# A change to a kernel

A Trainium2 kernel in Tile for eight cores. Each change is traced through the code before it is run; then its result is given, and at the end why.

## The reference

~~~python
import math
import jax
import jax.numpy as jnp
from jax import lax
import numpy as np
D_MODEL = 1024
BATCH = 1
SEQ = 512
DEPTH = 1
PLE_DIM = 256
POOL_WIDTH = D_MODEL // 2
POOL_GROUPS = 4
POOL_GROUP_DIM = POOL_WIDTH // POOL_GROUPS
POOL_WINDOWS = (2, 4, 8, 16)
SB_HEAD_DIM = 64
SB_HEADS = (D_MODEL // 2) // SB_HEAD_DIM
SB_WIDTH = SB_HEADS * SB_HEAD_DIM
Q_BLOCK = 128
N_BRANCHES = 2
OFF_Q = POOL_WIDTH
OFF_K = OFF_Q + SB_WIDTH
OFF_V = OFF_K + SB_WIDTH
OFF_GATE = OFF_V + SB_WIDTH
IN_WIDTH = OFF_GATE + N_BRANCHES * D_MODEL
N_GROUPS = 4
EXPERTS_PER_GROUP = 8
TOP_K_IN_GROUP = 2
D_EXPERT = D_MODEL // 2
LN_EPS = 1e-5
DEEPNORM_ALPHA = (2.0 * DEPTH) ** 0.25
DEEPNORM_BETA = (8.0 * DEPTH) ** -0.25
kernel_name = "hybrid_pool_stickbreak_hmoe_deepnorm"
def layer_norm(x, g, b):
    xf = x.astype(jnp.float32)
    mu = jnp.mean(xf, axis=-1, keepdims=True)
    var = jnp.mean(jnp.square(xf - mu), axis=-1, keepdims=True)
    y = (xf - mu) * lax.rsqrt(var + LN_EPS)
    return (y * g.astype(jnp.float32) + b.astype(jnp.float32)).astype(x.dtype)
def pool_mixer(u, w_pool, pool_scale):
    bsz, seq, _ = u.shape
    uf = u.astype(jnp.float32)
    csum = jnp.pad(jnp.cumsum(uf, axis=1), ((0, 0), (1, 0), (0, 0)))
    pos = jnp.arange(1, seq + 1, dtype=jnp.float32)
    outs = []
    for g, w in enumerate(POOL_WINDOWS):
        sl = slice(g * POOL_GROUP_DIM, (g + 1) * POOL_GROUP_DIM)
        cg = csum[..., sl]
        lo = jnp.pad(cg, ((0, 0), (w - 1, 0), (0, 0)))[:, :seq]
        cnt = jnp.minimum(pos, float(w))[None, :, None]
        outs.append((cg[:, 1:] - lo) / cnt - uf[..., sl])
    pooled = jnp.stack(outs, axis=2).astype(u.dtype)
    mixed = jnp.einsum('bsgc,gcd->bsgd', pooled, w_pool).reshape(bsz, seq, POOL_WIDTH)
    return mixed * pool_scale
def stick_breaking_attention(q, k, v):
    seq = q.shape[2]
    scale = 1.0 / math.sqrt(q.shape[-1])
    outs = []
    for qb in range(seq // Q_BLOCK):
        start = qb * Q_BLOCK
        end = start + Q_BLOCK
        qf = q[:, :, start:end].astype(jnp.float32)
        kf = k[:, :, :end].astype(jnp.float32)
        z = jnp.einsum('bhqd,bhkd->bhqk', qf, kf) * scale
        qpos = jnp.arange(start, end)
        kpos = jnp.arange(end)
        causal = kpos[None, :] < qpos[:, None]
        log_beta = jax.nn.log_sigmoid(z)
        log_rem = jnp.where(causal, jax.nn.log_sigmoid(-z), 0.0)
        later = lax.cumsum(log_rem, axis=3, reverse=True) - log_rem
        a = jnp.where(causal, jnp.exp(log_beta + later), 0.0)
        outs.append(jnp.einsum('bhqk,bhkd->bhqd', a.astype(v.dtype), v[:, :, :end]))
    return jnp.concatenate(outs, axis=2)
def hierarchical_moe(x, w_rg, b_rg, w_re, b_re, w_eg, w_eu, w_ed):
    bsz, seq, d = x.shape
    xt = x.reshape(-1, d)
    xf = xt.astype(jnp.float32)
    group_probs = jax.nn.softmax(xf @ w_rg.astype(jnp.float32) + b_rg.astype(jnp.float32), axis=-1)
    g_idx = jnp.argmax(group_probs, axis=-1)
    g_prob = jnp.take_along_axis(group_probs, g_idx[:, None], axis=1)[:, 0]
    expert_logits = jnp.einsum('td,gde->tge', xf, w_re.astype(jnp.float32)) + b_re.astype(jnp.float32)
    sel_logits = jnp.take_along_axis(expert_logits, g_idx[:, None, None], axis=1)[:, 0]
    top_vals, top_idx = lax.top_k(sel_logits, TOP_K_IN_GROUP)
    top_w = jax.nn.softmax(top_vals, axis=-1) * g_prob[:, None]
    within = jnp.sum(jax.nn.one_hot(top_idx, EXPERTS_PER_GROUP, dtype=jnp.float32) * top_w[..., None], axis=1)
    combine = (jax.nn.one_hot(g_idx, N_GROUPS, dtype=jnp.float32)[:, :, None] * within[:, None, :]).astype(x.dtype)
    y = jnp.zeros_like(xt)
    for g in range(N_GROUPS):
        for e in range(EXPERTS_PER_GROUP):
            h = jax.nn.silu(xt @ w_eg[g, e]) * (xt @ w_eu[g, e])
            y = y + (h @ w_ed[g, e]) * combine[:, g, e, None]
    return y.reshape(bsz, seq, d)
def setup_float32(seed: int = 0) -> dict:
    key = jax.random.key(0)
    ks = jax.random.split(key, 24)
    L, D = DEPTH, D_MODEL
    def nrm(k, shape, scale):
        return jax.random.normal(k, shape, jnp.float32) * scale
    col_scale = jnp.concatenate([
        jnp.ones((POOL_WIDTH + 2 * SB_WIDTH,), jnp.float32),
        jnp.full((SB_WIDTH,), DEEPNORM_BETA, jnp.float32),
        jnp.ones((N_BRANCHES * D,), jnp.float32)])
    return {
        "x": nrm(ks[0], (BATCH, SEQ, D), 1.0),
        "p": nrm(ks[1], (DEPTH, BATCH, SEQ, PLE_DIM), 1.0),
        "w_in": nrm(ks[2], (L, D, IN_WIDTH), D ** -0.5) * col_scale,
        "w_pool": nrm(ks[3], (L, POOL_GROUPS, POOL_GROUP_DIM, POOL_GROUP_DIM), POOL_GROUP_DIM ** -0.5),
        "pool_scale": 1.0 + nrm(ks[4], (L, POOL_WIDTH), 0.1),
        "w_pu": nrm(ks[5], (L, POOL_WIDTH, D), DEEPNORM_BETA * POOL_WIDTH ** -0.5),
        "w_au": nrm(ks[6], (L, SB_WIDTH, D), DEEPNORM_BETA * SB_WIDTH ** -0.5),
        "w_o": nrm(ks[7], (L, D, D), DEEPNORM_BETA * D ** -0.5),
        "ln1_g": 1.0 + nrm(ks[8], (L, D), 0.02),
        "ln1_b": nrm(ks[9], (L, D), 0.02),
        "w_rg": nrm(ks[10], (L, D, N_GROUPS), D ** -0.5),
        "b_rg": nrm(ks[11], (L, N_GROUPS), 0.01),
        "w_re": nrm(ks[12], (L, N_GROUPS, D, EXPERTS_PER_GROUP), D ** -0.5),
        "b_re": nrm(ks[13], (L, N_GROUPS, EXPERTS_PER_GROUP), 0.01),
        "w_eg": nrm(ks[14], (L, N_GROUPS, EXPERTS_PER_GROUP, D, D_EXPERT), DEEPNORM_BETA * D ** -0.5),
        "w_eu": nrm(ks[15], (L, N_GROUPS, EXPERTS_PER_GROUP, D, D_EXPERT), DEEPNORM_BETA * D ** -0.5),
        "w_ed": nrm(ks[16], (L, N_GROUPS, EXPERTS_PER_GROUP, D_EXPERT, D), DEEPNORM_BETA * D_EXPERT ** -0.5),
        "w_pg": nrm(ks[17], (L, D, D), D ** -0.5),
        "w_pp": nrm(ks[18], (L, PLE_DIM, D), DEEPNORM_BETA * PLE_DIM ** -0.5),
        "ln2_g": 1.0 + nrm(ks[19], (L, D), 0.02),
        "ln2_b": nrm(ks[20], (L, D), 0.02),
    }
def reference_float32(x, p, w_in, w_pool, pool_scale, w_pu, w_au, w_o, ln1_g, ln1_b,
              w_rg, b_rg, w_re, b_re, w_eg, w_eu, w_ed, w_pg, w_pp, ln2_g, ln2_b):
    bsz, seq, d = x.shape
    for i in range(DEPTH):
        proj = x @ w_in[i]
        u_pool = proj[..., :OFF_Q]
        q = proj[..., OFF_Q:OFF_K].reshape(bsz, seq, SB_HEADS, SB_HEAD_DIM).transpose(0, 2, 1, 3)
        k = proj[..., OFF_K:OFF_V].reshape(bsz, seq, SB_HEADS, SB_HEAD_DIM).transpose(0, 2, 1, 3)
        v = proj[..., OFF_V:OFF_GATE].reshape(bsz, seq, SB_HEADS, SB_HEAD_DIM).transpose(0, 2, 1, 3)
        gates = jax.nn.sigmoid(proj[..., OFF_GATE:].astype(jnp.float32)).astype(x.dtype)
        gates = gates.reshape(bsz, seq, N_BRANCHES, d)
        pool_out = pool_mixer(u_pool, w_pool[i], pool_scale[i])
        attn_out = stick_breaking_attention(q, k, v).transpose(0, 2, 1, 3).reshape(bsz, seq, SB_WIDTH)
        merged = gates[:, :, 0] * (pool_out @ w_pu[i]) + gates[:, :, 1] * (attn_out @ w_au[i])
        x = layer_norm(DEEPNORM_ALPHA * x + merged @ w_o[i], ln1_g[i], ln1_b[i])
        moe_out = hierarchical_moe(x, w_rg[i], b_rg[i], w_re[i], b_re[i], w_eg[i], w_eu[i], w_ed[i])
        ple = jax.nn.sigmoid(x @ w_pg[i]) * (p[i] @ w_pp[i])
        x = layer_norm(DEEPNORM_ALPHA * x + moe_out + ple, ln2_g[i], ln2_b[i])
    return x
_drawn_inputs = setup_float32
def setup_float32(seed=0):
    import zlib
    import numpy as np
    out = dict(_drawn_inputs(seed))
    spreads = {}
    factors = {'pool_scale': 4.084,
     'ln1_g': 2.983,
     'ln1_b': 2.861,
     'b_rg': 29.469,
     'b_re': 23.484,
     'ln2_g': 8.039,
     'ln2_b': 8.368}
    for name, (base, spread) in spreads.items():
        noise = np.random.default_rng([zlib.crc32(name.encode()), seed]).standard_normal(out[name].shape)
        drawn = base * np.exp(spread * noise) if base else spread * noise
        out[name] = jnp.asarray(drawn.astype(out[name].dtype))
    for name, factor in factors.items():
        out[name] = (out[name] * factor).astype(out[name].dtype)
    return out
def setup_inputs():
    return {k: jnp.asarray(v).astype(jnp.bfloat16) for k, v in setup_float32(0).items()}
def reference(**inputs):
    out = reference_float32(**{k: v.astype(jnp.float32) for k, v in inputs.items()})
    return jax.tree.map(lambda v: v.astype(jnp.bfloat16), out)
~~~

## The kernel

This version passes the check below.

~~~python
import numpy as np
import ml_dtypes
from concourse import mybir
import concourse.bass as bass
ALL = ("core_a", "core_b", "hbm")
BF = mybir.dt.bfloat16
F32 = mybir.dt.float32
U32 = mybir.dt.uint32
A = mybir.AluOpType
F = mybir.ActivationFunctionType
AX = mybir.AxisListType
ds = bass.ds
ALPHA = 2.0 ** 0.25
ALPHA_HI = float(np.float32(ALPHA).astype(ml_dtypes.bfloat16))
ALPHA_LO = ALPHA - ALPHA_HI
EPS = 1e-5
CAP = 64
LIM = CAP
DEPTH = 1 << 20
G8 = [list(range(8))]
def input_shard_spec():
    return {
        "w_pu": (None, None, ALL),
        "w_au": (None, None, ALL),
        "w_eg": (None, None, ALL, None, None),
        "w_eu": (None, None, ALL, None, None),
        "w_ed": (None, None, ALL, None, None),
        "w_pg": (None, None, ALL),
        "w_pp": (None, None, ALL),
    }
def _tables():
    desc = np.tile(np.array([4, 3, 2, 1, 0, 1, 2, 3, 4, 5, 6, 7])[None, :], (128, 1))
    gbase = np.tile(np.tile(np.arange(4) * CAP + 1, 4)[None, :], (128, 1))
    half = np.tile(np.array([-0.5, 0.0, EPS, 0.0])[None, :], (128, 1))
    cf = np.concatenate([desc, gbase, half], axis=1).astype(np.float32)
    bands = []
    for c in range(8):
        w = 2 << (c // 2)
        t = np.arange(512)
        cnt = np.minimum(t + 1, w)
        b = ((t[:, None] > t[None, :] - w) & (t[:, None] <= t[None, :])).astype(np.float64)
        b -= np.diag(cnt)
        b = np.concatenate([b[0:128, 0:128], b[128:256, 128:256], b[0:128, 128:256]], axis=1).astype(ml_dtypes.bfloat16)
        inv = np.tile((1.0 / cnt[:32]).astype(np.float32)[None, :], (128, 1))
        bands.append(np.concatenate([b, inv.view(ml_dtypes.bfloat16)], axis=1))
    return cf, np.stack(bands)
def kernel(tc, ins, outs):
    nc = tc.nc
    out = outs[0]
    cf_np, band_np = _tables()
    cf_d = nc.inline_tensor(cf_np, "ccf")
    band_d = nc.inline_tensor(band_np, "cband")
    x, p = ins["x"], ins["p"]
    w_in = ins["w_in"]
    with tc.sbuf_pool(name="sb", bufs=1) as sb, tc.psum_pool(name="ps", bufs=7) as pp, tc.psum_pool(name="pz", bufs=1) as pz:
        def T(shape, dt, name, tag=None):
            return sb.tile(shape, dt, name=name, tag=tag or name)
        def P(shape=(128, 512), dt=F32):
            return pp.tile(list(shape), dt, name="ps", tag="ps")
        force = {"on": False, "last": None}
        def in_order(i):
            if force["on"]:
                if force["last"] is not None:
                    after(i, force["last"])
                force["last"] = i
            return i
        def mm(*a, **k):
            return in_order(nc.tensor.matmul(*a, **k))
        def transpose(*a):
            return in_order(nc.tensor.transpose(*a))
        flow = []
        ctxs = {}
        def enter(cm):
            cc = cm.__enter__()
            ctxs[id(cc)] = cm
            return cc
        def leave(cc):
            ctxs[id(cc)].__exit__(None, None, None)
        def ld(out, in_, nbytes=1 << 16, depth=DEPTH, **kw):
            d = nc.sync.dma_start(out=out, in_=in_, **kw)
            flow.append((d, nbytes))
            tot = 0
            for e, b in reversed(flow[:-1]):
                tot += b
                if tot >= depth:
                    tc.add_manual_dep(d.ins, e.ins.name, mybir.DependencyInfo(mybir.DependencyClass.Sync, mybir.DependencyReason.DATA), reason="dma depth")
                    break
        def send(cc, k, dst, srcs, **pat):
            tot = 0
            for o, i in srcs:
                tot += cc.remote_dma_broadcast_einops(o, i, remote_sem=cc.sems[k], **pat)
            cc.wait_inc(cc.sems[k], tot, acquire=[dst])
        zt = T([128, 512], BF, "zt")
        nc.vector.memset(zt[:], 0.0)
        def warm(n, rhs=None, lhs=None):
            pd = P()
            lhs = zt[:, 0:128] if lhs is None else lhs
            for _ in range(n):
                mm(pd[0:lhs.shape[-1], :], lhs, zt[:] if rhs is None else rhs, start=True, stop=True)
        def after(late, early):
            tc.add_manual_dep(late.ins, early.ins.name, mybir.DependencyInfo(mybir.DependencyClass.NoSync, mybir.DependencyReason.SCHED_ONLY), reason="order")
        warm(9)
        lnr = T([128, 4, 1024], BF, "lnr", "weg2")
        nc.vector.memset(lnr[:], 0.0)
        xT = T([128, 8, 512], BF, "xT", "r0")
        pida = nc.scalar.partition_id()
        pid = nc.sync.partition_id()
        for h in range(2):
            nc.sync.dma_start_transpose(out=xT[:, 4 * h:4 * h + 4, :], in_=x[0, :, h * 512:(h + 1) * 512])
        w_sb = T([128, 8, 512], BF, "w_sb", "r1")
        def win(c0, n, off, per):
            nc.scalar.dma_start(
                out=w_sb[:, :, c0:c0 + n],
                in_=w_in[0, :, ds(pida * per + off, n)].rearrange("(k p) c -> p k c", p=128),
            )
        win(0, 64, 512, 64)
        win(64, 64, 1024, 64)
        win(128, 64, 0, 64)
        win(192, 64, 1536, 64)
        win(256, 128, 2048, 128)
        win(384, 128, 3072, 128)
        cf = T([128, 32], F32, "cf")
        psc = T([4, 128], BF, "psc")
        wrg = T([128, 2, 16], BF, "wrg")
        rb = T([64, 36], BF, "rb")
        cb = T([128, 512], BF, "cb")
        ident, tri, iota = cb[:, 0:128], cb[:, 128:256], cb[:, 256:512]
        band = T([128, 448], BF, "band")
        ld(band[:], band_d[ds(pid, 1), :, :].rearrange("o p f -> (o p) f"), nbytes=114688)
        inv = band[0:64, 384:448].bitcast(F32)
        wpool = T([128, 4, 128], BF, "wpool")
        ld(wpool[:], ins["w_pool"][0].rearrange("g (p b) d -> (g p) b d", b=4), nbytes=131072)
        w_pu = T([128, 4, 128], BF, "w_pu")
        ld(w_pu[:], ins["w_pu"][0].rearrange("(g p) d -> p g d", p=128), nbytes=262144)
        w_au = T([128, 4, 128], BF, "w_au")
        ld(w_au[:], ins["w_au"][0].rearrange("(p b) d -> p b d", b=4), nbytes=131072)
        desc4, iota8 = cf[0:64, 0:4], cf[0:64, 4:12]
        gbase, mhalf, epsv = cf[:, 12:28], cf[:, 28:29], cf[:, 29:31]
        xo = T([128, 512], BF, "xo")
        for h in range(2):
            ld(xo[h * 64:(h + 1) * 64, :], x[0, ds(pid * 64, 64), h * 512:(h + 1) * 512])
        w_o = T([128, 8, 1024], BF, "w_o", "big1")
        small = [(lnr[0:1, j, :], ins[nm][0:1, :]) for j, nm in enumerate(("ln1_g", "ln1_b", "ln2_g", "ln2_b"))]
        small += [
            (cf[:], cf_d[:, :]),
            (wrg[:], ins["w_rg"][0].rearrange("(h q k) g -> q h (k g)", q=128, k=4)),
            (rb[:, 0:4], ins["b_rg"][0:1, :].to_broadcast([64, 4])),
            (rb[:, 4:36], ins["b_re"][0:1, :, :].rearrange("o g e -> o (g e)").to_broadcast([64, 32])),
        ]
        ld(psc[:], ins["pool_scale"][0, :].rearrange("(g p) -> g p", p=128), nbytes=1 << 12)
        for j in range(8):
            ld(w_o[:, j, :], ins["w_o"][0, 128 * j:128 * j + 128], nbytes=1 << 18)
            for o, i in small[j:j + 1] if j < 7 else small[7:]:
                ld(o, i, nbytes=1 << 12, allow_slow_non_contiguous=True)
        w_pg = T([128, 8, 128], BF, "w_pg")
        ld(w_pg[:], ins["w_pg"][0].rearrange("(p k) c -> p k c", k=8), nbytes=1 << 18)
        w_pp = T([128, 2, 128], BF, "w_pp")
        p4 = T([128, 4, 256], BF, "p4")
        wre = T([128, 2, 4, 32], BF, "wre")
        small = [(wre[:, h], ins["w_re"][0, :, h * 512:(h + 1) * 512, :].rearrange("g (q k) e -> q g (k e)", k=4)) for h in range(2)]
        small += [(w_pp[:], ins["w_pp"][0].rearrange("(p k) c -> p k c", k=2))]
        small += [(p4[:, b, :], p[0, 0].rearrange("(r b a) f -> r b a f", b=4, a=16)[:, b]) for b in range(4)]
        weg, weu, wed = [], [], []
        gu3 = T([128, 2, 8, 512], BF, "gu3", "big1")
        for g in range(4):
            a = T([128, 8, 512], BF, f"weg{g}") if g < 3 else gu3[:, 0]
            b = T([128, 8, 512], BF, f"weu{g}") if g < 3 else gu3[:, 1]
            d = T([128, 4, 1024], BF, f"wed{g}")
            weg.append(a)
            weu.append(b)
            wed.append(d)
        for g in range(4):
            for src, dst in (("w_eg", weg[g]), ("w_eu", weu[g])):
                n = 2
                for j in range(0, 8, n):
                    ld(dst[:, j:j + n, :], ins[src][0, g, 0, 128 * j:128 * (j + n)].rearrange("(k p) f -> p k f", p=128), nbytes=n << 17)
                    if small:
                        ld(*small.pop(0), allow_slow_non_contiguous=True)
        for q in range(2):
            for n in range(4):
                for g in (2 * q, 2 * q + 1):
                    ld(wed[g][:, :, n * 256:(n + 1) * 256], ins["w_ed"][0, g, 0, :, n * 256:(n + 1) * 256].rearrange("(k p) d -> p k d", p=128), nbytes=1 << 18)
        ones = T([128, 128], BF, "ones")
        nc.gpsimd.memset(cb[:, 0:256], 0.0)
        nc.gpsimd.affine_select(out=ident, in_=ident, pattern=[[-1, 128]], compare_op=A.not_equal, fill=1.0, base=0, channel_multiplier=1)
        nc.gpsimd.affine_select(out=tri, in_=tri, pattern=[[-1, 128]], compare_op=A.is_ge, fill=1.0, base=0, channel_multiplier=1)
        nc.gpsimd.iota(out=iota, pattern=[[1, 256]], base=1, channel_multiplier=0, allow_small_or_imprecise_dtypes=True)
        nc.gpsimd.memset(ones[:], 1.0)
        mask = T([128, 512], BF, "mask")
        nc.gpsimd.memset(mask[:], 0.0)
        nc.gpsimd.affine_select(out=mask[:, 384:512], in_=mask[:, 384:512], pattern=[[-1, 128]], compare_op=A.is_gt, fill=1.0, base=0, channel_multiplier=1)
        Pt = []
        for i in range(4):
            n = 128 * (i + 1)
            t = T([128, n + 1], F32, f"Pt{i}")
            nc.gpsimd.memset(t[:, n:n + 1], 1.0)
            Pt.append(t)
        idh = T([128, 128], BF, "idh")
        idl = T([128, 128], BF, "idl")
        idf = T([128, 128], BF, "idf")
        ident32 = T([128, 128], F32, "ident32")
        pairm = T([128, 2, 64], F32, "pairm")
        nc.gpsimd.tensor_copy(out=ident32[:], in_=ident)
        nc.gpsimd.tensor_scalar(out=idh[:], in0=ident32[:], scalar1=ALPHA_HI, scalar2=None, op0=A.mult)
        nc.gpsimd.tensor_scalar(out=idl[:], in0=ident32[:], scalar1=ALPHA_LO, scalar2=None, op0=A.mult)
        nc.gpsimd.tensor_scalar(out=idf[:], in0=ident32[:], scalar1=0.5, scalar2=None, op0=A.mult)
        nc.gpsimd.tensor_tensor(out=pairm[:, 0, :], in0=ident32[:, 0:64], in1=ident32[:, 64:128], op=A.add)
        nc.gpsimd.tensor_scalar(out=pairm[:, 0, :], in0=pairm[:, 0, :], scalar1=0.5, scalar2=None, op0=A.mult)
        nc.gpsimd.tensor_copy(out=pairm[:, 1, :], in_=pairm[:, 0, :])
        pairmv = pairm[:].rearrange("p a b -> p (a b)")
        pr = T([128, 4, 512], BF, "pr", "xa")
        nc.gpsimd.tensor_copy(out=pr[0:1, 0, 1:2], in_=xT[0:1, 7, 0:1])
        pqk = P()
        force["on"] = True
        for k in range(8):
            mm(pqk[:], w_sb[:, k, 0:128], xT[:, k, :], start=k == 0, stop=k == 7)
            if k == 3:
                warm(5, xT[:, 0, :])
        qT = T([64, 512], BF, "qT")
        kT = T([64, 512], BF, "kT")
        nc.vector.tensor_copy(out=qT[:], in_=pqk[0:64, :])
        nc.scalar.copy(out=kT[:], in_=pqk[64:128, :])
        puv = P((128, 4, 128))
        uv = T([128, 4, 128], BF, "uv")
        def uv_mm(i):
            for k in range(8):
                mm(puv[:, i, :], xT[:, k, i * 128:(i + 1) * 128], w_sb[:, k, 128:256], start=k == 0, stop=k == 7)
        ar3 = T([128, 4, 256], BF, "ar3")
        ar1 = T([128, 4, 256], BF, "ar1")
        t0r = T([128, 8, 64], BF, "t0r")
        t1r = T([128, 8, 64], BF, "t1r")
        c1 = enter(tc.collective(replica_groups=G8, shared_outs=[pr[:], ar3[:], ar1[:], t0r[:], t1r[:]], sems=5))
        pair = dict(repeat="R (a b) t -> S (R a) b t", sizes={"a": 16, "b": 4})
        ats = {}
        sgs = {}
        def zs(i):
            n = 128 * (i + 1)
            z = P()
            mm(z[:, 0:n], qT[:, i * 128:(i + 1) * 128], kT[:, 0:n], start=True, stop=True)
            sgs[i] = T([128, n], F32, f"sg{i}")
            nc.scalar.activation(out=sgs[i][:], in_=z[:, 0:n], func=F.Sigmoid, scale=-0.125)
        def stick(i):
            n = 128 * (i + 1)
            sc = nc.vector.tensor_tensor_scan(
                out=Pt[i][:, 0:n][:, ::-1], data0=sgs[i][:, ::-1], data1=mask[:, 512 - n:512][:, ::-1], initial=1.0, op0=A.mult, op1=A.max)
            a = T([128, n], BF, f"a{i}")
            nc.vector.tensor_tensor(out=a[:], in0=Pt[i][:, 1:n + 1], in1=Pt[i][:, 0:n], op=A.subtract)
            ats[i] = a
            return sc
        uv_mm(0)
        uv_mm(1)
        nc.vector.tensor_copy(out=uv[:, 0:2, :], in_=puv[:, 0:2, :])
        zs(3)
        stick(3)
        uv_mm(2)
        uv_mm(3)
        nc.scalar.copy(out=uv[:, 2:4, :], in_=puv[:, 2:4, :])
        zs(2)
        zs(1)
        zs(0)
        ppl = P((64, 4, 128))
        for t in range(4):
            mm(ppl[:, t, :], uv[:, t, 0:64], band[:, 0:128] if t == 0 else band[:, 128:256], start=True, stop=t == 0)
            if t:
                mm(ppl[:, t, :], uv[:, t - 1, 0:64], band[:, 256:384], start=False, stop=True)
        stick(2)
        ps_ = T([64, 512], BF, "ps_")
        pplf = ppl[:].rearrange("p a t -> p (a t)")
        tt32 = nc.vector.tensor_tensor(out=ps_[:, 0:32], in0=pplf[:, 0:32], in1=inv, op=A.mult)
        after(stick(1), tt32)
        stick(0)
        nc.scalar.activation(out=ps_[:, 32:512], in_=pplf[:, 32:512], func=F.Copy, scale=inv[:, 31:32])
        send(c1, 0, pr[:], [(pr[:], ps_[:])], **pair)
        G = [T([128, 512], F32, f"G{j}") for j in range(2)]
        pgs = [P(), P()]
        def gate_mm(j, lo, hi):
            for k in range(lo, hi):
                mm(pgs[j][:], w_sb[:, k, 256 + j * 128:384 + j * 128], xT[:, k, :], start=k == 0, stop=k == 7)
        ars = []
        pav = P((64, 512))
        att = {}
        def tr(i):
            pt = P((128, 4, 128), BF)
            for j in range(i + 1):
                transpose(pt[:, j, :], ats[i][:, j * 128:(j + 1) * 128], ident)
            att[i] = T([128, i + 1, 128], BF, f"at{i}")
            nc.scalar.copy(out=att[i][:], in_=pt[:, 0:i + 1, :])
        def av(i):
            for j in range(i + 1):
                mm(pav[:, i * 128:(i + 1) * 128], uv[:, j, 64:128], att[i][:, j, :], start=j == 0, stop=j == i, skip_group_check=True)
            if i % 2 == 0:
                lo = 128 * i
                As = T([64, 256], BF, f"As{i}")
                nc.vector.tensor_copy(out=As[:], in_=pav[:, lo:lo + 256])
                ar = ar3 if i else ar1
                send(c1, 1 if i else 2, ar[:], [(ar[:], As[:])], **pair)
                ars.append((lo, ar))
        gate_mm(0, 0, 8)
        nc.scalar.activation(out=G[0][:], in_=pgs[0][:], func=F.Sigmoid)
        tr(3)
        ppc = P((128, 4), BF)
        transpose(ppc[:], psc[:], cb[0:4, 0:4])
        psct = T([128, 4], BF, "psct")
        nc.scalar.copy(out=psct[:], in_=ppc[:])
        w_ps = T([128, 4, 128], BF, "w_ps")
        nc.gpsimd.tensor_tensor(out=w_ps[:], in0=w_pu[:], in1=psct[:].unsqueeze(2).to_broadcast([128, 4, 128]), op=A.mult)
        pwt = P((128, 4, 128), BF)
        for b in range(4):
            transpose(pwt[:, b, :], wpool[:, b, :], ident)
        wpT = T([128, 4, 128], BF, "wpT")
        nc.scalar.copy(out=wpT[:], in_=pwt[:])
        gate_mm(1, 0, 2)
        av(3)
        tr(2)
        gate_mm(1, 2, 4)
        av(2)
        tr(1)
        tr(0)
        gate_mm(1, 4, 8)
        nc.scalar.activation(out=G[1][:], in_=pgs[1][:], func=F.Sigmoid)
        av(1)
        av(0)
        pwm = P((128, 4, 128))
        for b in range(4):
            for g in range(4):
                mm(pwm[32 * g:32 * g + 32, b, :], wpT[:, b, 32 * g:32 * g + 32], w_ps[:, g, :], start=True, stop=True, skip_group_check=True)
        wmix = T([128, 4, 128], BF, "wmix")
        nc.scalar.copy(out=wmix[:], in_=pwm[:])
        force["on"] = False
        pP = P()
        for b in range(4):
            mm(pP[:], wmix[:, b, :], pr[:, b, :], start=b == 0, stop=b == 3)
        t0 = T([128, 512], BF, "t0")
        nc.vector.tensor_tensor(out=t0[:], in0=pP[:], in1=G[0][:], op=A.mult)
        send(c1, 3, t0r[:], [(t0r[:], t0[:].rearrange("p (s t) -> p s t", s=8))], rearrange="R p S t -> S p R t")
        t1 = T([128, 512], BF, "t1")
        for lo, ar in ars:
            pA = P((128, 256))
            for r in range(4):
                mm(pA[:], w_au[:, r, :], ar[:, r, :], start=r == 0, stop=r == 3)
            t1_i = nc.vector.tensor_tensor(out=t1[:, lo:lo + 256], in0=pA[:], in1=G[1][:, lo:lo + 256], op=A.mult)
        send(c1, 4, t1r[:], [(t1r[:], t1[:].rearrange("p (s t) -> p s t", s=8))], rearrange="R p S t -> S p R t")
        leave(c1)
        pX = pz.tile([128, 512], F32, name="pz", tag="pz")
        after(mm(pX[:], idh[:], xo[:], start=True, stop=False, skip_group_check=True), force["last"])
        mm(pX[:], idl[:], xo[:], start=False, stop=False, skip_group_check=True)
        lnp = T([128, 4, 512], BF, "lnp")
        for j in range(4):
            pb = P()
            for h in range(2):
                mm(pb[h * 64:(h + 1) * 64, :], ones[:, 0:64], lnr[:, j, h * 512:(h + 1) * 512], start=True, stop=True, skip_group_check=True)
            nc.scalar.copy(out=lnp[:, j, :], in_=pb[:])
        for ti, tr in enumerate((t0r, t1r)):
            for k in range(8):
                for h in range(2):
                    mm(pX[h * 64:(h + 1) * 64, :], tr[:, k, :], w_o[:, k, h * 512:(h + 1) * 512], start=False, stop=ti == 1 and k == 7, skip_group_check=True)
        def layer_norm(src, gi, nm, outs_, mid=None, after=None, warm_n=0):
            st = T([128, len(outs_), 6], F32, "st" + nm) if gi else T([128, 1, 6], F32, "st" + nm)
            mv = T([128, 2], F32, "mv" + nm)
            w = 512 // st.shape[1]
            for c in range(st.shape[1]):
                nc.vector.bn_stats(out=st[:, c, :], in_=src[:, c * w:c * w + w])
            nc.vector.bn_aggr(out=mv[:], in_=st[:])
            nc.vector.scalar_tensor_tensor(out=mv[:, 1:2], in0=mv[:, 0:1], scalar=mv[:, 0:1], in1=mv[:, 1:2], op0=A.mult, op1=A.add)
            pm = P((128, 2))
            if warm_n:
                warm(warm_n, t1r[:].rearrange("p s t -> p (s t)"))
            mm(pm[:], pairmv, mv[:], start=True, stop=True)
            ms = T([128, 2], F32, "ms" + nm)
            nc.vector.tensor_tensor(out=ms[:], in0=pm[:], in1=epsv, op=A.add)
            va = T([128, 1], F32, "va" + nm)
            nc.vector.scalar_tensor_tensor(out=va[:], in0=ms[:, 0:1], scalar=ms[:, 0:1], in1=ms[:, 1:2], op0=A.mult, op1=A.subtract, reverse1=True)
            if mid:
                mid()
            rs = T([128, 1], F32, "rs" + nm)
            nc.gpsimd.tensor_tensor(out=rs[:], in0=va[:], in1=mhalf, op=A.pow)
            xg = T([128, 512], F32, "xg" + nm, "G0")
            nc.vector.scalar_tensor_tensor(out=xg[:], in0=src[:], scalar=ms[:, 0:1], in1=lnp[:, gi, :], op0=A.subtract, op1=A.mult)
            if after:
                after(xg, rs)
            for o, c0, n in outs_:
                nc.vector.scalar_tensor_tensor(out=o[:], in0=xg[:, c0:c0 + n], scalar=rs[:], in1=lnp[:, gi + 1, c0:c0 + n], op0=A.mult, op1=A.add)
        x1b = T([128, 512], BF, "x1b")
        x1f = T([128, 512], F32, "x1f")
        hold = {}
        wrf = T([128, 2, 4, 36], F32, "wrf")
        wrf_i = nc.vector.tensor_copy(out=wrf[:, :, :, 0:4], in_=wrg[:].rearrange("q h (k g) -> q h k g", g=4))
        after(wrf_i, t1_i)
        for h in range(2):
            wrf_i = nc.vector.tensor_copy(
                out=wrf[:, h, :, 4:36].rearrange("q k (g e) -> q k g e", e=8),
                in_=wre[:, h].rearrange("q g (k e) -> q k g e", e=8))
            after(wrf_i, t1_i)
        def logits(xt):
            pl = P((64, 36))
            for k in range(4):
                for h in range(2):
                    hold["lg"] = mm(pl[:], xt[:, k, h * 64:(h + 1) * 64], wrf[:, h, k, :], start=(k == 0 and h == 0), stop=(k == 3 and h == 1))
            return pl
        pbt = P((128, 4, 128), BF)
        for k in range(4):
            transpose(pbt[:, k, :], lnp[:, 1, k:512:4], ident)
        bt = T([128, 4, 128], F32, "bt", "G1")
        nc.scalar.copy(out=bt[:], in_=pbt[:])
        brow = T([64, 36], F32, "brow")
        def router_bias():
            pbr = logits(bt)
            nc.vector.tensor_tensor(out=brow[:], in0=pbr[:], in1=rb[:], op=A.add)
        def route(xg, rs):
            hold["rs"] = rs
            ptx = P((128, 4, 128))
            for k in range(4):
                transpose(ptx[:, k, :], xg[:, k:512:4], ident32[:])
            xgb = bt[:].rearrange("p a b -> p (a b)").bitcast(BF)[:, 0:512]
            x1t = T([128, 4, 128], F32, "x1t")
            nc.scalar.copy(out=x1t[:], in_=ptx[:])
            warm(2, xgb)
            hold["pl"] = logits(x1t)
            warm(6, xgb)
        layer_norm(pX, 0, "1", [(x1b, 0, 512), (x1f, 0, 512)], mid=router_bias, after=route, warm_n=5)
        x1lo = T([128, 512], BF, "x1lo", "kT")
        nc.gpsimd.tensor_tensor(out=x1lo[:], in0=x1f[:], in1=x1b[:], op=A.subtract)
        xall = T([128, 4, 1024], BF, "xall", "r1")
        cw = T([128, 4, 4], F32, "cw")
        plr = T([64, 8, 128], BF, "plr")
        cnts = T([1, 8, 16], F32, "cnts")
        c2 = enter(tc.collective(replica_groups=G8, shared_outs=[xall[:], cw[:], plr[:], cnts[:]], sems=4))
        send(
            c2, 0, xall[:], [(xall[:, :, h * 512:(h + 1) * 512], x1b[h * 64:(h + 1) * 64, :]) for h in range(2)],
            repeat="R (b a) f -> S (R a) b f", sizes={"a": 16, "b": 4})
        lg = T([64, 36], F32, "lg")
        nc.vector.scalar_tensor_tensor(out=lg[:], in0=hold["pl"][:], scalar=hold["rs"][0:64, :], in1=brow[:], op0=A.mult, op1=A.add)
        rsc = T([64, 16], F32, "rsc")
        gmx, ngm, gs_, m4, e10, den, w1 = [rsc[:, i:i + 1] for i in range(7)]
        oh4 = T([64, 4], F32, "oh4")
        sc4 = T([64, 4], F32, "sc4")
        sel = T([64, 8], F32, "sel")
        tmp = T([64, 4, 8], F32, "tmp")
        ge = T([64, 4], F32, "ge")
        v8 = T([64, 8], F32, "v8")
        i8 = T([64, 8], U32, "i8")
        if8 = T([64, 2], F32, "if8")
        oa = T([64, 8], F32, "oa")
        ob = T([64, 8], F32, "ob")
        nc.vector.tensor_reduce(out=gmx, in_=lg[:, 0:4], axis=AX.X, op=A.max)
        nc.gpsimd.tensor_scalar(out=ngm, in0=gmx, scalar1=-1.0, scalar2=None, op0=A.mult)
        nc.scalar.activation(out=ge[:], in_=lg[:, 0:4], func=F.Exp, bias=ngm, accum_out=gs_)
        nc.vector.scalar_tensor_tensor(out=sc4[:], in0=lg[:, 0:4], scalar=gmx, in1=desc4, op0=A.is_equal, op1=A.mult)
        nc.vector.tensor_reduce(out=m4, in_=sc4[:], axis=AX.X, op=A.max)
        nc.vector.tensor_scalar(out=oh4[:], in0=sc4[:], scalar1=m4, scalar2=None, op0=A.is_equal)
        nc.vector.tensor_tensor(out=tmp[:], in0=lg[:, 4:36].rearrange("p (g e) -> p g e", g=4), in1=oh4[:].unsqueeze(2).to_broadcast([64, 4, 8]), op=A.mult)
        nc.vector.tensor_reduce(out=sel[:], in_=tmp[:].rearrange("p g e -> p e g"), axis=AX.X, op=A.add)
        nc.vector.max(out=v8[:], in_=sel[:])
        nc.scalar.activation(out=e10, in_=v8[:, 0:1], func=F.Exp, scale=-1.0, bias=v8[:, 1:2])
        nc.vector.max_index(out=i8[:], in_max=v8[:], in_values=sel[:])
        nc.vector.tensor_copy(out=if8[:], in_=i8[:, 0:2])
        nc.vector.tensor_scalar(out=oa[:], in0=iota8, scalar1=if8[:, 0:1], scalar2=None, op0=A.is_equal)
        nc.vector.tensor_scalar(out=ob[:], in0=iota8, scalar1=if8[:, 1:2], scalar2=None, op0=A.is_equal)
        nc.vector.scalar_tensor_tensor(out=den, in0=e10, scalar=1.0, in1=gs_, op0=A.add, op1=A.mult)
        nc.vector.scalar_tensor_tensor(out=ob[:], in0=ob[:], scalar=e10, in1=oa[:], op0=A.mult, op1=A.add)
        nc.vector.reciprocal(out=w1, in_=den)
        cs = T([64, 8, 4], F32, "cs")
        nc.vector.tensor_tensor(out=cs[:], in0=ob[:].unsqueeze(2).to_broadcast([64, 8, 4]), in1=oh4[:].unsqueeze(1).to_broadcast([64, 8, 4]), op=A.mult)
        cs_i = nc.vector.tensor_scalar(out=cs[:], in0=cs[:], scalar1=w1, scalar2=None, op0=A.mult)
        send(c2, 1, cw[:], [(cw[:], cs[:])], rearrange="R (b a) S g -> S (R a) b g", sizes={"a": 16, "b": 4})
        pTv = T([128, 2, 4, 128], BF, "pTv")
        ptp = P((128, 2, 4, 128), BF)
        for k in range(2):
            for b in range(4):
                transpose(ptp[:, k, b, :], p4[:, b, k:256:2], ident)
        after(nc.vector.tensor_copy(out=pTv[:], in_=ptp[:]), cs_i)
        pZ = pz.tile([128, 512], F32, name="pz", tag="pz")
        after(mm(pZ[:], idh[:], x1b[:], start=True, stop=False, skip_group_check=True), hold["lg"])
        mm(pZ[:], idl[:], x1b[:], start=False, stop=False, skip_group_check=True)
        mm(pZ[:], idh[:], x1lo[:], start=False, stop=False, skip_group_check=True)
        x1T = T([128, 8, 4, 128], BF, "x1T", "r0")
        for b in range(4):
            px = P((128, 8, 128), BF)
            for k in range(8):
                transpose(px[:, k, :], xall[:, b, k:1024:8], ident)
            for k in range(0, 8, 4):
                nc.scalar.copy(out=x1T[:, k:k + 4, b, :], in_=px[:, k:k + 4, :])
        pgt = P((128, 4, 128))
        ppp = P((128, 4, 128))
        def ple_mm(b, dep=None):
            for k in range(8):
                m = mm(pgt[:, b, :], x1T[:, k, b, :], w_pg[:, k, :], start=k == 0, stop=k == 7)
                if dep is not None:
                    after(m, dep)
            for k in range(2):
                mm(ppp[:, b, :], pTv[:, k, b], w_pp[:, k, :], start=k == 0, stop=k == 1)
        ple_mm(0)
        ple_mm(1)
        mk = T([128, 4, 4], BF, "mk")
        nc.vector.tensor_scalar(out=mk[:], in0=cw[:], scalar1=0.0, scalar2=None, op0=A.is_gt)
        ppf = P((128, 16))
        mkf = mk[:].rearrange("p b g -> p (b g)")
        mm(ppf[:], tri, mkf, start=True, stop=False, skip_group_check=True)
        for i in range(1, 4):
            ppf_i = mm(ppf[:, 4 * i:16], ones[:], mkf[:, 0:16 - 4 * i], start=False, stop=i == 3, skip_group_check=True)
        def dispatch(pos, valid):
            ok = T([128, 16], F32, "ok")
            nc.vector.scalar_tensor_tensor(out=ok[:], in0=pos, scalar=float(LIM), in1=valid, op0=A.is_lt, op1=A.mult)
            sl = T([128, 16], F32, "sl")
            nc.vector.tensor_tensor(out=sl[:], in0=pos, in1=gbase, op=A.add)
            nc.vector.tensor_tensor(out=sl[:], in0=sl[:], in1=ok[:], op=A.mult)
            slot = T([128, 4], F32, "slot")
            nc.vector.tensor_reduce(out=slot[:], in_=sl[:].rearrange("p (b g) -> p b g", g=4), axis=AX.X, op=A.add)
            S = T([128, 4, 256], BF, "S")
            for b in range(4):
                hold["S"] = nc.vector.tensor_scalar(out=S[:, b, :], in0=iota, scalar1=slot[:, b:b + 1], scalar2=None, op0=A.is_equal)
            return S
        def gather(S):
            xg = T([128, 8, 256], BF, "xgat")
            for kk in range(4):
                pg = P((128, 2, 256))
                for k2 in range(2):
                    k = kk * 2 + k2
                    for b in range(4):
                        mm(pg[:, k2, :], xall[:, b, k * 128:(k + 1) * 128], S[:, b, :], start=b == 0, stop=b == 3)
                if kk % 2:
                    nc.scalar.copy(out=xg[:, 2 * kk:2 * kk + 2, :], in_=pg[:])
                else:
                    nc.vector.tensor_copy(out=xg[:, 2 * kk:2 * kk + 2, :], in_=pg[:])
            return xg
        def scatter_tables(S):
            pws = P((128, 2, 2))
            for q in range(2):
                for b in range(4):
                    mm(pws[:, q, :], S[:, b, q * 128:(q + 1) * 128], whl[:, b, :], start=b == 0, stop=b == 3)
            ws = T([128, 2], F32, "ws")
            nc.vector.tensor_reduce(out=ws[:], in_=pws[:], axis=AX.X, op=A.add)
            pst = P((128, 2, 4, 128), BF)
            for q in range(2):
                for b in range(4):
                    transpose(pst[:, q, b, :], S[:, b, q * 128:(q + 1) * 128], ident)
            ST = T([128, 2, 4, 128], BF, "ST")
            nc.vector.tensor_copy(out=ST[:], in_=pst[:])
            return ws, ST
        def experts(xg, ws, done):
            ys = T([128, 2, 1024], BF, "ys", "ar3")
            hts = []
            for g in range(4):
                ph = P((128, 2, 4, 64))
                for w, W in enumerate((weg[g], weu[g])):
                    for m in range(4):
                        for k in range(8):
                            mm(ph[:, w, m, :], W[:, k, m * 128:(m + 1) * 128], xg[:, k, g * 64:(g + 1) * 64], start=k == 0, stop=k == 7)
                sg = T([128, 4, 64], F32, f"sil{g}", ("sg1", "sg2", "sg3", "Pt3")[g])
                nc.scalar.activation(out=sg[:], in_=ph[:, 0], func=F.Silu)
                ht = T([128, 4, 64], BF, f"ht{g}")
                hts.append(ht)
                nc.vector.tensor_tensor(out=ht[:], in0=sg[:], in1=ph[:, 1], op=A.mult)
            for q in range(2):
                w = 256 if q else 512
                for c in range(0, 1024, w):
                    py = P((128, w))
                    for m in range(4):
                        for e in range(2):
                            mm(py[e * 64:(e + 1) * 64, :], hts[2 * q + e][:, m, :], wed[2 * q + e][:, m, c:c + w], start=m == 0, stop=m == 3)
                    nc.scalar.activation(out=ys[:, q, c:c + w], in_=py[:], func=F.Copy, scale=ws[:, q:q + 1])
                    if q:
                        done(c // 256, ys)
            return ys
        ple_mm(2, ppf_i)
        ple_mm(3, ppf_i)
        warm(2, xall[:, 0, 0:512], mkf)
        S = dispatch(ppf[:], mkf)
        s_last = hold["S"]
        wt = T([128, 4], F32, "wt")
        nc.vector.tensor_reduce(out=wt[:], in_=cw[:], axis=AX.X, op=A.add)
        whl = T([128, 4, 2], BF, "whl")
        nc.vector.tensor_copy(out=whl[:, :, 0], in_=wt[:])
        nc.vector.tensor_tensor(out=whl[:, :, 1], in0=wt[:], in1=whl[:, :, 0], op=A.subtract)
        xg = gather(S)
        ws, ST = scatter_tables(S)
        pcur = T([128, 16], F32, "pcur")
        nc.vector.tensor_copy(out=pcur[:], in_=ppf[:])
        pcn = P((1, 4))
        for b in range(4):
            mm(pcn[:], ones[:, 0:1], mkf[:, 4 * b:4 * b + 4], start=b == 0, stop=b == 3)
        cnt = T([1, 16], F32, "cnt")
        nc.vector.tensor_reduce(out=cnt[:], in_=pcn[:].unsqueeze(1).to_broadcast([1, 16, 4]), axis=AX.X, op=A.max)
        send(c2, 3, cnts[:], [(cnts[:], cnt[:])], repeat="R p c -> S p R c")
        th = T([128, 4, 128], F32, "th", "ar1")
        nc.scalar.activation(out=th[:], in_=pgt[:], func=F.Tanh, scale=0.5)
        ple = T([128, 4, 128], BF, "ple")
        ple_i = nc.vector.scalar_tensor_tensor(out=ple[:], in0=th[:], scalar=1.0, in1=ppp[:], op0=A.add, op1=A.mult)
        after(ple_i, s_last)
        send(c2, 2, plr[:], [(plr[:], ple[:])], rearrange="R (S a) b c -> S (b a) R c", sizes={"a": 16, "b": 4})
        leave(c2)
        for h in range(2):
            mm(pZ[h * 64:(h + 1) * 64, :], idf[0:64, 0:64], plr[:, 4 * h:4 * h + 4, :].rearrange("p r c -> p (r c)"), start=False, stop=False, skip_group_check=True)
        yb = T([128, 4, 1024], BF, "yb", "xa")
        yr = T([128, 8, 512], BF, "yr", "r0")
        O = [T([128, 8, 256], BF, f"O{j}", ("O0", "ar1")[j]) for j in range(2)]
        def scatter(ST, ys, c, add):
            for b in range(4):
                po = P((128, 256))
                for q in range(2):
                    mm(po[:], ST[:, q, b, :], ys[:, q, c:c + 256], start=q == 0, stop=q == 1)
                o = yb[:, b, c:c + 256]
                if add:
                    nc.vector.tensor_tensor(out=o, in0=po[:], in1=o, op=A.add)
                elif b % 2:
                    nc.scalar.copy(out=o, in_=po[:])
                else:
                    nc.vector.tensor_copy(out=o, in_=po[:])
        def open_sum():
            return enter(tc.collective(replica_groups=G8, shared_outs=[yr[:], O[0][:], O[1][:]], sems=6))
        def send_sum(cc, j):
            hs, c = slice(j // 2 * 64, j // 2 * 64 + 64), j % 2 * 256
            dst = yr[hs, :, c:c + 256]
            send(cc, j, dst, [(dst, yb[:, :, j * 256:(j + 1) * 256])], rearrange="R (S a) b f -> S (b a) R f", sizes={"a": 16, "b": 4})
        def finish(cc, nm):
            for j in range(4):
                n, c = j // 2, j % 2 * 256
                hs = slice(n * 64, (n + 1) * 64)
                if j == 2:
                    warm(3, yb[:, 3, 512:1024])
                for r in range(8):
                    mm(pZ[hs, c:c + 256], ident[hs, hs], yr[hs, r, c:c + 256], start=False, stop=r == 7, skip_group_check=True)
            ob2 = [T([128, 256], BF, f"ob2{j}") for j in range(2)]
            layer_norm(pZ, 2, nm, [(ob2[0], 0, 256), (ob2[1], 256, 256)])
            for j in range(2):
                send(cc, 4 + j, O[j][:], [(O[j][:], ob2[j][:])], repeat="R p f -> S p R f")
            leave(cc)
            for j in range(2):
                for h, eng in ((0, nc.sync), (1, nc.scalar)):
                    c0 = h * 512 + j * 256
                    eng.dma_start(
                        out=out[0, :, c0:c0 + 256].rearrange("(r t) f -> t r f", t=64),
                        in_=O[j][h * 64:(h + 1) * 64, :, :])
        c3 = open_sum()
        def piece(j, ys):
            scatter(ST, ys, j * 256, False)
            send_sum(c3, j)
        experts(xg, ws, piece)
        mosti = T([1, 1], mybir.dt.int32, "mosti")
        nc.vector.tensor_reduce(out=mosti[:], in_=cnts[:].rearrange("p r c -> p (r c)"), axis=AX.X, op=A.max)
        most = nc.values_load(mosti[0:1, 0:1], min_val=0, max_val=512)
        finish(c3, "2")
        with tc.If(most > LIM):
            nc.vector.memset(yb[:], 0.0)
            with tc.For_i(0, (most - 1) // LIM):
                nc.vector.tensor_scalar(out=pcur[:], in0=pcur[:], scalar1=-float(LIM), scalar2=None, op0=A.add)
                valid = T([128, 16], F32, "valid")
                nc.vector.scalar_tensor_tensor(out=valid[:], in0=pcur[:], scalar=0.0, in1=mkf, op0=A.is_ge, op1=A.mult)
                S2 = dispatch(pcur[:], valid[:])
                xg2 = gather(S2)
                ws2, ST2 = scatter_tables(S2)
                experts(xg2, ws2, lambda j, ys: scatter(ST2, ys, j * 256, True))
            c4 = open_sum()
            for j in range(4):
                send_sum(c4, j)
            finish(c4, "3")
~~~

## The check

Each version is built for the chip and then run in the instruction-level simulator with its race detector on. The run must end, and the outputs must be finite and agree with the reference within bounds. A version can fail by a data race, a semaphore race, a deadlock, NaN or inf, wrong values, a read of memory that it has not written, or a refusal by the build. The simulator fills memory that was never written with NaN and refuses most reads of bytes that still belong to an earlier tile. Tile gives a tile its slot at its first write; tiles of one tag take their slots in the order in which the code first writes them, while other ready work may be reordered; a deadlock over slots is found when the kernel is built. The race detector takes semaphore waits and drains, with what follows from them, as order. Queue order serves between TensorE's matmuls and transposes, except in the row-tile case below; on another engine it does not order a compute instruction's write after an earlier compute instruction's read, whatever the distance. It also counts as data races, when nothing orders them, two engines on one PSUM bank and 32-partition quadrant, reads included; two matmuls from different row tiles of one tiling mode into one bank and quadrant; and two Pool instructions in which different Q7 cores both read or both write the same 16 partitions, the cores being counted from each operand's start partition. A wait on an engine's compute instruction covers its earlier compute instructions. Most reads of SBUF or PSUM bytes last written under another tensor's name are refused, padding included.

## Change 1, to the kernel above

~~~diff
--- before.py
+++ after.py
@@ -537,7 +537,7 @@
             ST = T([128, 2, 4, 128], BF, "ST")
             nc.vector.tensor_copy(out=ST[:], in_=pst[:])
             return ws, ST
-        def experts(xg, ws, done):
+        def experts(xg, ws, pre, post):
             ys = T([128, 2, 1024], BF, "ys", "ar3")
             hts = []
             for g in range(4):
@@ -553,14 +553,18 @@
                 nc.vector.tensor_tensor(out=ht[:], in0=sg[:], in1=ph[:, 1], op=A.mult)
             for q in range(2):
                 w = 256 if q else 512
+                for j in range(3 if q else 0):
+                    pre(j, ys)
                 for c in range(0, 1024, w):
                     py = P((128, w))
                     for m in range(4):
                         for e in range(2):
                             mm(py[e * 64:(e + 1) * 64, :], hts[2 * q + e][:, m, :], wed[2 * q + e][:, m, c:c + w], start=m == 0, stop=m == 3)
                     nc.scalar.activation(out=ys[:, q, c:c + w], in_=py[:], func=F.Copy, scale=ws[:, q:q + 1])
+                    if q and c == 256:
+                        pre(3, ys)
                     if q:
-                        done(c // 256, ys)
+                        post(c // 256, ys)
             return ys
         ple_mm(2, ppf_i)
         ple_mm(3, ppf_i)
@@ -594,18 +598,21 @@
         yb = T([128, 4, 1024], BF, "yb", "xa")
         yr = T([128, 8, 512], BF, "yr", "r0")
         O = [T([128, 8, 256], BF, f"O{j}", ("O0", "ar1")[j]) for j in range(2)]
-        def scatter(ST, ys, c, add):
+        pos = {}
+        def scatter(ST, ys, j, q):
+            if q == 0:
+                pos[j] = [P((128, 2, 256)) for _ in range(2)]
             for b in range(4):
-                po = P((128, 256))
-                for q in range(2):
-                    mm(po[:], ST[:, q, b, :], ys[:, q, c:c + 256], start=q == 0, stop=q == 1)
-                o = yb[:, b, c:c + 256]
+                mm(pos[j][b // 2][:, b % 2, :], ST[:, q, b, :], ys[:, q, j * 256:(j + 1) * 256], start=q == 0, stop=q == 1, skip_group_check=True)
+        def collect(j, add):
+            for h in range(2):
+                o = yb[:, 2 * h:2 * h + 2, j * 256:(j + 1) * 256]
                 if add:
-                    nc.vector.tensor_tensor(out=o, in0=po[:], in1=o, op=A.add)
-                elif b % 2:
-                    nc.scalar.copy(out=o, in_=po[:])
+                    nc.vector.tensor_tensor(out=o, in0=pos[j][h][:], in1=o, op=A.add)
+                elif h:
+                    nc.scalar.copy(out=o, in_=pos[j][h][:])
                 else:
-                    nc.vector.tensor_copy(out=o, in_=po[:])
+                    nc.vector.tensor_copy(out=o, in_=pos[j][h][:])
         def open_sum():
             return enter(tc.collective(replica_groups=G8, shared_outs=[yr[:], O[0][:], O[1][:]], sems=6))
         def send_sum(cc, j):
@@ -632,10 +639,11 @@
                         out=out[0, :, c0:c0 + 256].rearrange("(r t) f -> t r f", t=64),
                         in_=O[j][h * 64:(h + 1) * 64, :, :])
         c3 = open_sum()
-        def piece(j, ys):
-            scatter(ST, ys, j * 256, False)
+        def post(j, ys):
+            scatter(ST, ys, j, 1)
+            collect(j, False)
             send_sum(c3, j)
-        experts(xg, ws, piece)
+        experts(xg, ws, lambda j, ys: scatter(ST, ys, j, 0), post)
         mosti = T([1, 1], mybir.dt.int32, "mosti")
         nc.vector.tensor_reduce(out=mosti[:], in_=cnts[:].rearrange("p r c -> p (r c)"), axis=AX.X, op=A.max)
         most = nc.values_load(mosti[0:1, 0:1], min_val=0, max_val=512)
@@ -649,7 +657,10 @@
                 S2 = dispatch(pcur[:], valid[:])
                 xg2 = gather(S2)
                 ws2, ST2 = scatter_tables(S2)
-                experts(xg2, ws2, lambda j, ys: scatter(ST2, ys, j * 256, True))
+                def post2(j, ys):
+                    scatter(ST2, ys, j, 1)
+                    collect(j, True)
+                experts(xg2, ws2, lambda j, ys: scatter(ST2, ys, j, 0), post2)
             c4 = open_sum()
             for j in range(4):
                 send_sum(c4, j)
~~~

### Trace

1. Hunks in order.
 - `experts` signature: `done` becomes `pre, post`.
 - `experts` q loop: at q=1, `pre(0..2)` runs before any `py`; `pre(3, ys)` runs after the activation at c=256; `post` replaces `done`. Touches `ys` and tag "ps".
 - `scatter`: now takes j and q; q=0 creates two tiles `P((128, 2, 256))` kept in dict `pos`; four matmuls per call, `start=q == 0, stop=q == 1`, `skip_group_check=True`.
 - New `collect(j, add)`: two PSUM reads of [128, 2, 256] into `yb`.
 - `piece` becomes `post`: scatter with q=1, collect, `send_sum`. Semaphore indices are unchanged.
 - The overflow loop gets `post2` and the same lambda.

2. Names and shapes. `dispatch(pos, valid)` has its own parameter `pos`, so the dict does not shadow it. `P((128, 2, 256))` is 2*256*4 = 2048 bytes per partition, exactly one bank, so each of the 7 "ps" slots holds one. The matmul output `pos[j][b // 2][:, b % 2, :]` is 256 fp32 columns, half a bank. In `collect`, `yb[:, 2 * h:2 * h + 2, j * 256:(j + 1) * 256]` is [128, 2, 256], matching the tile. VectorE and ScalarE may read PSUM, with one PSUM input each; `yb` is in SBUF. Legal.

3. Do `ys` reads precede their writes? `pre(0)` reads `ys[:, 0, 0:256]`, and `pre(3)` reads `ys[:, 0, 768:1024]`. q=0 writes both halves by `ys[:, q, c:c + w]` with w=512 at c=0 and 512, ahead of every `pre`. `post(c // 256)` reads `ys[:, 1, c:c + 256]` after the activation that writes it. Tile turns these into waits, so no stale read here.

4. Can "ps" slots run out? At q=1, `pre(0)`, `pre(1)`, `pre(2)` hold 6 banks. `py` at c=0 is the seventh. `post(0)` finishes pos[0] and `collect(0)` reads both banks, freeing 2. `py` at c=256 takes a free bank. `pre(3)` needs 2: pos[1] and pos[2] hold 4, `py` 1, pos[3] 2, total 7. At c=512, `post(1)` has freed 2 more. The slots come from a free pool, and every release needed lies earlier in code than the write that needs it: `collect(0)` precedes pos[3], and the first `py` is released by its activation. Before the loop, `pgt` and `ppp` are finished by `th` and `ple`, whose inputs do not depend on the experts. No cycle over slots appears.

5. Two groups in one bank: does the accumulation survive? For j=0, take tile pos[0][0], holding b=0 in columns 0-255 and b=1 in columns 256-511. The output spans 128 partitions, so all four quadrants are written.
 - q=0, b=0: start=True clears the bank's bits, writes columns 0-255, and sets their bits.
 - q=0, b=1: start=True again. The Trainium skill's PSUM page states that a first matmul clears the bits of the whole 2 KiB bank in the quadrants it writes, not just of its own columns. The bits of columns 0-255 go clear (data stays); columns 256-511 are written and set.
 - q=1, b=0: start=False, bits clear, so columns 0-255 are overwritten with the q=1 product; the q=0 product is lost.
 - q=1, b=1: start=False, bits set, so columns 256-511 accumulate correctly.
 The same happens in pos[0][1] to b=2 (lost) and b=3 (kept).

6. Could a different issue order close this? The q=1 matmuls need `ys[:, 1, ...]`, written only by the activation after the `py` matmuls of q=1; all q=0 matmuls need only `ST` and `ys[:, 0, ...]`. In code, all four starts of a j come before its q=1 matmuls. If the scheduler swapped b=0 and b=1 at q=0, then b=1 would lose instead. Only b0q0, b0q1, b1q0, b1q1 would be safe, and nothing asks for that order.

7. Did the earlier code keep the groups apart? Before, each b had its own `po` and ran q=0 then q=1 back to back. The shared banks `puv`, `ph` and `pgt` complete one group before the next start: `uv_mm(i)` runs k=0..7 for one column range. `ppf` starts once over its full 16 columns and then adds. `pX` also starts over all 512 columns. The new interleaving is therefore different in kind.

8. Would the group check object? `skip_group_check=True` sits on the new matmul, so the group check is switched off there. The skill says the chip raises no error for this, only wrong numbers. The simulator follows the written bits, so it reproduces the loss.

9. Middle and last j: j=2 repeats step 5 at `pre(2)`. j=3 issues `pre(3)` after `py` at c=256, then `post(3)`, with both starts again before both adds. So all four column blocks lose the q=0 product for b=0 and b=2.

10. How large is the loss? q=0 holds groups 0 and 1 (`hts[2 * q + e]`). Tokens in blocks b=0 and 2, half of them, routed to group 0 or 1 lose their whole expert output from every core. Lost data is replaced by the finite q=1 product, zero for those tokens because their columns in that half of S are zero. `moe_out` is of order 1 beside a residual of a few units, and `ln2_g` scales by about 8. That is far past rounding.

11. Races in `collect`: reads of pos[j][h] come after the q=1 matmuls in the same bank, which Tile's bank tracking orders. The ScalarE and VectorE reads are of different banks. Both writers of `yb` touch disjoint ranges, and `send_sum` waits on them. The overflow loop uses the same pair of calls with `add=True` and has the same loss.

12. Weighing: slots, shapes and orders hold as printed. The second start in each bank is certain on any plausible schedule and gives finite but incorrect sums. The forecast is wrong values.

Verdict before the run: it gives wrong values (chance of passing: 4 in 100).

### Result

The version gave wrong values.

~~~text
AssertionError: relative error 1.093776e-01 > 2e-2
assert 0.10937762490451551 < 0.02
~~~

## Trying a fix

Step 5 of the trace found this fault. In `scatter` at `q == 0`, the second `start=True` in each bank clears the bits of the first block. Blocks 0 and 2 then lose their `q == 0` product, which gives the finite relative error 1.093776e-01 against 2e-2. The repair needs one start per bank, issued first.

~~~diff
--- before.py
+++ after.py
@@ -604,5 +604,8 @@
                 pos[j] = [P((128, 2, 256)) for _ in range(2)]
             for b in range(4):
-                mm(pos[j][b // 2][:, b % 2, :], ST[:, q, b, :], ys[:, q, j * 256:(j + 1) * 256], start=q == 0, stop=q == 1, skip_group_check=True)
+                m = mm(pos[j][b // 2][:, b % 2, :], ST[:, q, b, :], ys[:, q, j * 256:(j + 1) * 256], start=q == 0 and b % 2 == 0, stop=q == 1, skip_group_check=True)
+                if q == 0 and b % 2:
+                    after(m, first)
+                first = m
         def collect(j, add):
             for h in range(2):
~~~

The even block's start clears the whole bank, so the odd block's first matmul overwrites its cleared columns and both `q == 1` products add. The `after` edge keeps the start ahead within the queue and points backwards in code, so it adds no cycle. Slots stay at seven at most. The remaining risk is an objection to an unstarted group, or a slot or race fault hidden by the wrong values. A pass is likely. Chance of passing: 87 in 100.

The patched version passed the check.

The pass confirms that one start per bank keeps both products within the bound. It does not prove the `after` edge needed, and the patched version was not run on a chip. The patch cures the fault. Both users of `scatter`, the main pass and the overflow loop, get the repair.

## Why change 1 failed

The Trainium skill's PSUM page gives the deciding rule: of two groups open at once on disjoint columns of one bank and quadrant, only the first matmul issued there may carry the start. The second group then finds clear bits and overwrites its own columns. Before the change each block had its own `po` and ran its two products one after the other, so no other start fell between them. The page measured the clearing on trn2, so a chip would lose the sums too, without an error.

The trace in hindsight. The forecast was right, and step 5 decided it. The result bears out step 10 on the size: the error is about 5.5 times the bound, though its "of order 1" was an estimate, not a count. A false remark, in step 6: "Only b0q0, b0q1, b1q0, b1q1 would be safe". The order b1q0, b1q1, b0q0, b0q1 is safe too, since either way one group ends before the other starts. The finding does not rest on it. Step 4's peak of 7 banks recounts correctly, and the patched version leaves that count as it was. The runs showed no second fault.

To carry over. When a change splits an accumulation so that two groups stay open in one PSUM bank and quadrant, check that the groups use disjoint columns and that no matmul but the first issued there carries `start`, above all where `skip_group_check=True` is set.
